# A change to a kernel

A Trainium2 kernel in raw Bass. Each change is traced through the code before it is run; then its result is given, and at the end why.

## The inputs

From the reference program:

~~~python
D_MODEL = 2048
BATCH = 1
SEQ = 512
DEPTH = 2
DEC_BATCH = 8
DEC_SEQ = 4
PAST_LEN = 1024
PAGE_SIZE = 128
N_EVEN = (DEPTH + 1) // 2
N_ODD = DEPTH // 2
WINDOW = 128
HD_A = 64
H_A = (D_MODEL // 2) // HD_A
H_A_KV = max(1, H_A // 8)
G_A = H_A // H_A_KV
W_A = H_A * HD_A
NUM_BUCKETS = 32
MAX_DISTANCE = 128
H_B = 4
DV_B = (D_MODEL // 2) // H_B
DK_B = DV_B // 2
W_B = H_B * DV_B
GLA_RANK = 16
GLA_TAU = 16.0
GLA_CHUNK = 64
H_C = 8
DK_C = D_MODEL // H_C
DV_C = 2 * DK_C
W_C = H_C * DV_C
RET_CHUNK = 128
ROPE_BASE = 10000.0
EPS = 1e-6
NEG_INF = -1e30
EVEN_SPLITS = (W_A, H_A_KV * HD_A, H_A_KV * HD_A, W_A, H_B * DK_B, H_B * DK_B, W_B, W_B, GLA_RANK)
ODD_SPLITS = (H_C * DK_C, H_C * DK_C, W_C, W_C)
kernel_name = "hybrid_swa_gla_retention_decode_step"
_drawn_inputs = setup_inputs
def setup_inputs(seed: int = 0) -> dict:
    key = jax.random.key(seed)
    ks = iter(jax.random.split(key, 32))
    def nrm(shape, scale=1.0):
        return jax.random.normal(next(ks), shape, jnp.float32) * scale
    def gain(shape):
        return 1.0 + nrm(shape, 0.02)
    w_buf = min(WINDOW, PAST_LEN)
    d_in_even = sum(EVEN_SPLITS)
    d_in_odd = sum(ODD_SPLITS)
    return {
        "x_prompt": nrm((BATCH, SEQ, D_MODEL)),
        "x_sample": nrm((DEC_BATCH, DEC_SEQ, D_MODEL)),
        "cache_swa_k": nrm((N_EVEN, DEC_BATCH, w_buf, H_A_KV, HD_A)),
        "cache_swa_v": nrm((N_EVEN, DEC_BATCH, w_buf, H_A_KV, HD_A)),
        "state_gla": nrm((N_EVEN, DEC_BATCH, H_B, DK_B, DV_B), 0.5),
        "state_ret": nrm((N_ODD, DEC_BATCH, H_C, DK_C, DV_C), 0.5),
        "c_prompt": nrm((BATCH, D_MODEL)),
        "c_sample": nrm((DEC_BATCH, D_MODEL)),
        "rel_bias": nrm((NUM_BUCKETS, H_A), 0.5),
        "ada_w_even": nrm((N_EVEN, D_MODEL, 3 * D_MODEL), 0.5 * D_MODEL ** -0.5),
        "ada_b_even": nrm((N_EVEN, 3 * D_MODEL), 0.02),
        "norm_g_even": gain((N_EVEN, D_MODEL)),
        "w_in_even": nrm((N_EVEN, D_MODEL, d_in_even), D_MODEL ** -0.5),
        "w_lr_even": nrm((N_EVEN, GLA_RANK, H_B * DK_B), GLA_RANK ** -0.5),
        "b_lr_even": nrm((N_EVEN, H_B * DK_B), 0.02),
        "qn_g_even": gain((N_EVEN, HD_A)),
        "kn_g_even": gain((N_EVEN, HD_A)),
        "sinks_even": nrm((N_EVEN, H_A), 0.5),
        "gla_g_even": gain((N_EVEN, DV_B)),
        "w_out_even": nrm((N_EVEN, W_A + W_B, D_MODEL), (W_A + W_B) ** -0.5),
        "ada_w_odd": nrm((N_ODD, D_MODEL, 3 * D_MODEL), 0.5 * D_MODEL ** -0.5),
        "ada_b_odd": nrm((N_ODD, 3 * D_MODEL), 0.02),
        "norm_g_odd": gain((N_ODD, D_MODEL)),
        "w_in_odd": nrm((N_ODD, D_MODEL, d_in_odd), D_MODEL ** -0.5),
        "ret_g_odd": gain((N_ODD, DV_C)),
        "w_out_odd": nrm((N_ODD, W_C, D_MODEL), W_C ** -0.5),
    }
def setup_inputs(seed=0):
    import zlib
    import numpy as np
    out = dict(_drawn_inputs(seed))
    spreads = {}
    factors = {'rel_bias': 5.401,
     'b_lr_even': 6.316,
     'qn_g_even': 174.958,
     'sinks_even': 200.0,
     'gla_g_even': 8.0,
     'norm_g_odd': 2.81,
     'ret_g_odd': 70.353}
    for name, (base, spread) in spreads.items():
        noise = np.random.default_rng([zlib.crc32(name.encode()), seed]).standard_normal(out[name].shape)
        drawn = base * np.exp(spread * noise) if base else spread * noise
        out[name] = __import__('jax').numpy.asarray(drawn.astype(out[name].dtype))
    for name, factor in factors.items():
        out[name] = (out[name] * factor).astype(out[name].dtype)
    return out
~~~

## The kernel

This version passes the check below. Parts that the changes do not touch are left out, as marked.

~~~python
from contextlib import ExitStack
import math
import numpy as np
import concourse.bass as bass
from concourse import mybir
ALU = mybir.AluOpType
ACT = mybir.ActivationFunctionType
AX = mybir.AxisListType.X
F32 = mybir.dt.float32
F32R = mybir.dt.float32r
D = 2048
KT = D // 128
SEQ, NB, NQ = 512, 8, 4
NS = NB * NQ
T = SEQ + NS
HALF = T // 2
# ... lines 17 to 20 left out
C_QB, C_KB, C_VB, C_GB, C_LR = 2304, 2816, 3328, 4352, 5376
C_QC, C_KC, C_VC, C_GC = 0, 2048, 4096, 8192
HA, HB, HC = 16, 4, 8
# ... lines 24 to 32 left out
PAIRS = ((C_VC, 512, 0, 4), (C_VC, 512, 256, 6), (C_QC, 256, 0, 0), (C_KC, 256, 0, 2), (C_GC, 512, 0, 8), (C_GC, 512, 256, 10))
# ... lines 34 to 97 left out
def build(nc, I, O, C):
    ctx = ExitStack()
    with ctx:
        def sb(name, shape, dt=F32):
            return ctx.enter_context(nc.sbuf_tensor(name, shape, dt))
        def sem(name):
            return ctx.enter_context(nc.semaphore(name))
        ds = bass.ds
        ident, ones = sb("ident", [128, 128]), sb("ones", [128, 128])
# ... lines 107 to 114 left out
        def over(name, shape, dt, at):
            return nc.alloc_sbuf_tensor_at(name, shape, dt, offset=at)
        wh_at = here()
        WH = sb("W_hi", [128, 2, KT, 128], F32R)
        wl_at = here()
        WL = sb("W_lo", [128, 2, KT, 128], F32R)
        ah_at = here()
        AH = sb("act_hi", [128, KT, T], F32R)
# ... lines 123 to 135 left out
        def u(at, *shape, base=None):
            n = int(np.prod(shape))
            v = (U if base is None else base)[:, at:at + n]
# ... lines 139 to 144 left out
        AD = ctx.enter_context(nc.psum_tensor("AD", [128, 512], F32))
        X = ctx.enter_context(nc.psum_tensor("X", [128, 5, 512], F32))
# ... lines 147 to 203 left out
        TH = over("mixed_act_hi", [128, 3, 8, HALF], F32R, r3_at)
# ... lines 205 to 208 left out
        rstd1, tk1, ts1, G1 = (u(at, *shape, base=U2) for at, shape in
                               ((0, (T,)), (544, (2, 512)), (1568, (KT, NS)), (2080, (KT, 9))))
        s1, s2 = (rb[:, at:at + 1024].rearrange("p (k n) -> p k n", k=8) for at in (0, 1024))
        DST = [rb[:, at:at + 2 * T].rearrange("p (e t) -> p e t", e=2) for at in (2048, 3136, 4352)]
        p2, p3 = rb[:, 5440:5984], rb[:, 5984:6528]
        cos, sin = rb[:, 6528:7072], rb[:, 7072:7616]
        def w_hi(pos):
            sl = UNIT_SLOT[pos]
            return WH[:, 1 - sl // 2, 8 * (sl % 2):8 * (sl % 2) + 8]
        def w_lo(pos):
            sl = UNIT_SLOT[pos]
            return WL[:, 1 - sl // 2, 8 * (sl % 2):8 * (sl % 2) + 8]
# ... lines 221 to 225 left out
        WLf = over("W_lo_plain", [128, 2 * KT * 128], F32, wl_at)
        R3q = R3[:, :, :].rearrange("p (q e) t -> p q e t", q=4)
        Gt, Vt, QK, Ot = ((R3q[:, 0], ALf[:, 2]), (R3q[:, 2], ALf[:, 1]), (R3q[:, 1], ALf[:, 0]), (R3q[:, 3], ALf[:, 3]))
        KTKs, KTK, CTs = AHf[:, 4352:4608], AHf[:, 4608:5632].rearrange("p (t n) -> p t n", t=4), AHf[:, 5632:6144]
# ... lines 230 to 235 stand in the diff
        r1 = u(3036, T)
        smp1 = u(4256, NS)
        SB = [u(1024 * b, 2, 512, base=U2) if b < 4 else u(4328 + 1024 * (b - 4), 2, 512) for b in range(NB)]
        SQ = [Vt[h % 2] if h < HC - 1 else u(0, 4, T, base=U2) for h in range(HC)]
# ... lines 240 to 246 left out
        def step_banks(x):
            return (X[:, 0, :], X[:, 1, :], X[:, 2, :], X[:, 3, :]) if quad(x) else (X[:, 4, :], AD[:, :]) * 2
        def step_updates(x, part):
            return [(part // 2, g) for g in range(4) if not quad(x) and g // 2 == part % 2 or quad(x) and part % 2 == 0]
        RAOFF = [0, 512, 896, 1152]
# ... lines 252 to 275 left out
        B = {}
        for new, old, used in (
                ("c_vt", "b_vt", 4), ("c_kt", "b_kt", 4), ("c_sc", "b_at", 4), ("c_st", "b_dS", 4),
                ("c_so", "b_sr", 4), ("c_co", "b_so", 4), ("c_o", "b_o", 8), ("c_ms", "b_ms", 4),
                ("c_up", "b_ssb", 16), ("p_done01", "a_sc", 8), ("c_ctv", "a_ptV", 16), ("c_ra", "b_atm", 4),
                ("c_qp", "b_qk", 12), ("c_km", "b_kdm", 16), ("c_upv", "b_sup", 32), ("c_ssq", "b_sq1", 4),
                ("c_gate", "b_gate", 8), ("t_sum", "b_la", 8), ("t_lo", "b_dif", 4), ("p_rot", "a_qn", 8),
                ("c_cta", "b_vta", 16), ("c_kta", "b_kta", 16), ("c_cst", "b_ln", 8), ("c_sr", "b_src", 4),
# ... lines 284 to 289 left out
        c_g, c_t, c_m = ((s[f"c_{n}0"], s[f"c_{n}1"]) for n in "gtm")
# ... lines 291 to 297 left out
        class Chain:
            def __init__(self, eng, sm):
                self.eng, self.sm, self.base, self.total, self.k, self.per = eng, sm, 0, 0, 0, None
            def loop(self, i, per):
                assert self.per is None
# ... lines 303 to 319 left out
        def _(sp):
            def load(n, par, src, cols=128):
                if not isinstance(n, int) or n >= 2:
                    sp.wait_ge(s["lo"], n - 1)
                sp.dma_start(slot[par][:, :, 0:cols], src).then_inc(wld[par], 16)
# ... lines 325 to 363 left out
            with sp.Fori(0, HB) as h:
                src = (ds(h * 128 + C_QB, 128), ds(h * 128 + C_KB, 128), ds(h * 256 + C_VB, 128),
# ... lines 366 to 374 left out
            for p in range(NP):
                c0, per, off, _ = PAIRS[p % 6]
                for i in range(2):
# ... lines 378 to 385 left out
                    at = c0 + per * (p // 6) + off + 128 * i
                    sp.dma_start(slot[1 - i], wio[:, :, at:at + 128]).then_inc(p_raw[i], 16)
            def head_in(h, what, at, dst, sm):
                for n in range(3):
                    sp.wait_ge(p_st[n], B_st[n] + 32 * (h + 1))
                sp.dma_start(dst, proj_d[h, at:at + 4].rearrange("k p t -> p k t")).then_inc(sm, 16)
            def table_in(h):
                sp.dma_start(RTt[h % 2], C["ret"][h]).then_inc(c_t[h % 2], 16)
# ... lines 394 to 397 left out
            def state_out(h, kk):
                sp.wait_ge(s["c_cst"], B["c_cst"] + 2 * h + kk + 1)
                sp.dma_start(O[5][0, 0, h, 128 * kk:128 * kk + 128], CST[:, kk]).then_inc(s["c_pst"], 16)
# ... lines 401 to 427 left out
            for h in range(HC):
# ... lines 429 to 432 left out
                if n < HC:
# ... lines 434 to 444 left out
                    else:
                        sp.wait_ge(s["c_kta"], B["c_kta"] + 5 * h)
# ... lines 447 to 488 left out
        def _(pool):
# ... lines 490 to 497 left out
            for a, b, src in ((0, 48, be), (48, 96, bo), (96, 112, ge), (112, 128, go)):
                pool.dma_start(vr[a:b, :], src).then_inc(s["vld"], 16)
            for a, b, src in ((0, 16, I["c_prompt"][0].rearrange("(r c) -> r c", c=128)),
                              (16, 18, I["gla_g_even"][0].rearrange("(r c) -> r c", c=128)),
                              (18, 22, I["ret_g_odd"][0].rearrange("(r c) -> r c", c=128))):
                pool.dma_start(vr2[a:b, :], src).then_inc(s["vld"], 16)
# ... lines 504 to 506 left out
            for dst, src in ((sel[:, :], C["sel"]), (ones[:, :], C["ones"])):
                pool.dma_start(dst, src).then_inc(s["vld"], 16)
# ... lines 509 to 536 left out
            for k, src in ((6, I["cache_swa_k"]), (7, I["cache_swa_v"])):
                pool.dma_start(O[k][0][:, 0:WIN - NQ], src[0][:, NQ:WIN]).then_inc(s["swa_st"], 16)
# ... lines 539 to 586 left out
            def out_product(w, src, dst):
                def load(m, j):
                    pool.dma_start(resb[:, j], src[ds(m * 2 + j, 1)].rearrange("k p t -> p (k t)")).then_inc(rld[j], 16)
                def store(m, j):
                    if w < 2:
                        wait_for(s["wy"], m * 2 + (16 * w + j + 1))
                        y = R3[:, ds(m * 2 + j, 1), :].rearrange("p k t -> p (k t)") if w == 0 else yst[:, j]
                        pool.dma_start(dst[ds(m * 2 + j, 1)].rearrange("k p t -> p (k t)"), y).then_inc(yst_s[j], 16)
# ... lines 595 to 696 left out
        def _(act):
# ... lines 698 to 702 left out
            def split_hi(n, par):
# ... lines 704 to 708 left out
                A(WH[:, par], first_raw if isinstance(n, int) and n < 2 else slot[par], ACT.Copy).then_inc(s["hi"], 1)
            def evac(n, c, dst, func=ACT.Copy):
                (act.wait_ge if isinstance(n, int) else wait_for)(s["half"], n * 2 + (c + 1))
                return A(dst, PJ[:, c, 0:HALF], func).then_inc(s["ev"], 1)
# ... lines 713 to 724 left out
            def first_rows(unit):
# ... lines 726 to 728 left out
                A(arow0[:, unit % 2], AD[:, 0:256] if unit % 2 == 0 else X[:, 4, 0:256], ACT.Copy).then_inc(s["ad_rows"], 1)
# ... lines 730 to 734 left out
            def first_norm(p):
                for k in (2 * p, 2 * p + 1):
                    act.wait_ge(s["tset"], k + 1)
                    A(AH[:, k, 0:SEQ], tk[:, k % 2], ACT.Identity, bias=mod[0][:, k, 0:1]).then_inc(s["hi_t"], 1)
                act.wait_ge(s["sset0"], p + 1)
                A(AH[:, 2 * p:2 * p + 2, SEQ:T], hs0[:, p % 2], ACT.Copy).then_inc(s["hs_t0"], 1)
# ... lines 741 to 771 left out
            def ada_rows(unit):
                act.wait_ge(s["ad_done"], unit)
                A(arow, AD[:, 0:256], ACT.Copy).then_inc(s["ad_rows"], 1)
            def first_pair_hi(i):
                act.wait_ge(p_raw[i], 16)
                act.wait_ge(s["half"], 2 * (N_W0 + KT - 1 + i))
                A(WH[:, 1 - i], slot[1 - i], ACT.Copy).then_inc(s["p_hi"], 1)
# ... lines 779 to 782 left out
            def norm1():
# ... lines 784 to 788 left out
                for k in range(KT):
# ... lines 790 to 797 left out
                    A(AH[:, k], RB[:, k], ACT.Copy).then_inc(s["hi_t"], 1)
# ... lines 799 to 906 left out
            def gla_rstd(h, bank=0):
                act.wait_ge(s["b_ms"], h * 1 + 1)
                rsqrt_mean(sq0, bank, 256).then_inc(s["b_rb"], 1)
            def mixed_hi(w, k):
# ... lines 911 to 918 left out
                A(AH[:, k], mixed_tile(w, k), ACT.Copy).then_inc(s["m_hi"], 1)
# ... lines 920 to 1044 left out
            def mixed_hi_t(j):
# ... lines 1046 to 1049 left out
                if j < 3:
                    dst = TH[:, (0, 1, 2)[j]]
                else:
                    act.wait_ge(s["p_done01"], B["p_done01"] + 6)
                    dst = AH[:, 0:8, HALF:T]
                A(dst, (RB[:, 0:8, 0:HALF], RB[:, 0:8, HALF:T], RB[:, 8:16, HALF:T], RB[:, 8:16, 0:HALF])[j], ACT.Copy)\
                    .then_inc(s["t_hi"], 1)
            def pair01_evac(p):
                order = ((0, 0, PJ[:, 0]), (0, 1, PJ[:, 1]), (1, 0, X[:, 0]), (1, 1, X[:, 1])) if p == 0 else \
                    ((0, 1, X[:, 3]), (1, 1, AD), (0, 0, X[:, 2]), (1, 0, X[:, 4]))
                for n, (e, c, bank) in enumerate(order):
                    act.wait_ge(s["p_done01"], B["p_done01"] + 4 * p + n + 1)
                    A(DST[p][:, e, c * HALF:(c + 1) * HALF], bank[:, 0:HALF], ACT.Copy).then_inc(s["p_ev01"], 1)
# ... lines 1063 to 1086 left out
            for p in range(2, NP):
# ... lines 1088 to 1099 left out
                act.wait_ge(s["p_free"], freed(p) + 3)
                A(DST[p % 3][:, 0, 0:HALF], PJ[:, 0, 0:HALF], ACT.Copy).then_inc(s["p_c11"], 1)
                pair_hi(p, 6)
                if p + 1 < NP:
                    pair_hi(p + 1, 0)
# ... lines 1105 to 1113 stand in the diff
                RT = RTt[h % 2]
# ... lines 1115 to 1130 stand in the diff
                    act.wait_ge(s["c_pst"], 32 * h)
                A(CST[:, kk], X[:, kk, :], ACT.Copy).then_inc(s["c_cst"], 1)
            def head_rstd(h):
                act.wait_ge(s["c_ms"], B["c_ms"] + h + 1)
                if h > 0:
# ... lines 1136 to 1138 left out
                else:
                    A(r1[:, 0:HALF], AD[:, 0:HALF], ACT.Ln, bias=eps[:, 0:1], scale=1.0 / 512).then_inc(s["c_rs"], 1)
# ... lines 1141 to 1143 left out
            def output_copied(h, e):
# ... lines 1145 to 1147 left out
                A(Ot[h % 2][:, e, 0:SEQ], (X[:, 2, :], X[:, 3, :], AD[:, :], X[:, 0, :])[e], ACT.Copy).then_inc(s["c_oe"], 1)
# ... lines 1149 to 1158 left out
                act.wait_ge(s["c_oe"], B["c_oe"] + 4 * h + 4)
                A(SQ[h], Ot[h % 2], ACT.Square).then_inc(s["c_sq"], 1)
            values_out(0)
            keys_out(0)
            for n in range(3):
# ... lines 1164 to 1169 stand in the diff
                    head_rstd(h - 1)
                state_copied(h, 1)
                output_copied(h, 0)
                output_copied(h, 1)
                if final:
# ... lines 1175 to 1201 left out
        def _(dve):
            link = Chain(dve, s["v_chain"])
            V = nc.vector
            TT, TS, STT = V.tensor_tensor, V.tensor_scalar, V.scalar_tensor_tensor
            def split_lo(n, par):
                dve.wait_ge(s["hi"], n + 1)
                raw_w = first_raw if isinstance(n, int) and n < 2 else slot[par]
                TT(WL[:, par], raw_w, WH[:, par].bitcast(F32), ALU.subtract).then_inc(s["lo"], 1)
# ... lines 1210 to 1222 left out
            def first_mod(unit):
                at = 2 * (unit // 2) + KT * (unit % 2)
                dve.wait_ge(s["ad_sel"], unit + 1)
                src = (AD[:, 256:288] if unit % 2 == 0 else X[:, 4, 256:288]).rearrange("p (a b) -> p a b", b=16)[:, :, 0:9]
                TT(mod[0][:, at:at + 2, :], src,
                   vecT[:, at:at + 2].unsqueeze(2).to_broadcast([128, 2, 9]), ALU.add).then_inc(s["ad_ev"], 1)
            def first_norm(p):
                two = slice(2 * p, 2 * p + 2)
# ... lines 1231 to 1234 left out
                for k in (2 * p, 2 * p + 1):
                    if k >= 2:
                        dve.wait_ge(s["nl"], k - 1)
                    STT(tk[:, k % 2], R3[:, k, 0:SEQ], G[:, k, 0:1], rstd[:, 0:SEQ], ALU.mult, ALU.mult).then_inc(s["tset"], 1)
# ... lines 1239 to 1246 left out
                for k in (2 * p, 2 * p + 1):
                    dve.wait_ge(s["hi_t"], k + 1)
                    STT(AL[:, k, 0:SEQ], tk[:, k % 2], mod[0][:, k, 0:1], AH[:, k, 0:SEQ].bitcast(F32),
                        ALU.add, ALU.subtract).then_inc(s["nl"], 1)
                dve.wait_ge(s["hs_t0"], p + 1)
                TT(AL[:, two, SEQ:T], hh, AH[:, two, SEQ:T].bitcast(F32), ALU.subtract).then_inc(s["nls0"], 1)
            x_tile(0)
            dve.wait_ge(s["vec_ps"], 3)
            link(V.tensor_copy(vecT[:, :], AD[:, 0:128]))
            link(V.tensor_copy(vecT2[:, :], AD[:, 128:152]))
            link(V.tensor_copy(craw[:, :, 0], AD[:, 128:144]))
            V.tensor_copy(craw[:, :, 1:9], AD[:, 256:384].rearrange("p (b k) -> p k b", b=NB)).then_inc(s["vec_sb"], 1)
# ... lines 1259 to 1285 left out
            def first_pair_lo(i):
                dve.wait_ge(s["p_hi"], i + 1)
                TT(WL[:, 1 - i], slot[1 - i], WH[:, 1 - i].bitcast(F32), ALU.subtract).then_inc(s["p_lo"], 1)
            def second_pair_lo(sl):
                dve.wait_ge(s["p_hi"], 2 + (1, 3, 2, 4)[sl])
                TT(w_lo(sl), w_raw(sl // 2, sl % 2), w_hi(sl).bitcast(F32), ALU.subtract).then_inc(s["p_lo"], 1)
            def norm1():
# ... lines 1293 to 1298 left out
                def low(k):
                    dve.wait_ge(s["hi_t"], KT + k + 1)
                    TT(AL[:, k], RB[:, k], AH[:, k].bitcast(F32), ALU.subtract).then_inc(s["nl"], 1)
                for k in range(KT):
                    if k >= 2:
                        dve.wait_ge(s["n_tile"], B["n_tile"] + k - 1)
                    STT(tk1[:, k % 2], R3[:, k, 0:SEQ], G1[:, k, 0:1], rstd1[:, 0:SEQ], ALU.mult, ALU.mult).then_inc(s["tset"], 1)
# ... lines 1306 to 1328 left out
            STT(kn, QT, vecT2[:, 23:24], E, ALU.mult, ALU.mult).then_inc(s["kn_ready"], 1)
# ... lines 1330 to 1348 left out
            def maxima(i, e):
# ... lines 1350 to 1356 left out
                TS(nm, mx, sk2[:, e:e + 1], -1.0, ALU.max, ALU.mult).then_inc(s["a_mxd"], 1)
# ... lines 1358 to 1362 left out
            def pair_of_heads(i, first=False):
# ... lines 1364 to 1384 left out
                STT(QN, QT, qg8, E, ALU.mult, ALU.mult).then_inc(s["a_qn"], 1)
# ... lines 1386 to 1408 left out
            TS(nm, mx, skrow, -1.0, ALU.max, ALU.mult).then_inc(s["s_vec"], 1)
# ... lines 1410 to 1438 left out
            def gla_head(h, first):
# ... lines 1440 to 1443 left out
                STT(LAt.rearrange("p a b -> p (a b)"), X[:, 0, :], 0.0, T1[:, 0:SEQ], ALU.min, ALU.subtract).then_inc(s["b_la"], 1)
                STT(LAs[0:NS], X[0:NS, 1, 0:128], 0.0, T2[0:NS, 0:128], ALU.min, ALU.subtract).then_inc(s["b_la"], 1)
# ... lines 1446 to 1470 left out
                TT(T1[:, SEQ:T].rearrange("p (b t) -> p b t", t=NQ), blast[:, 8:16].unsqueeze(2).to_broadcast([128, NB, NQ]),
                   bs, ALU.subtract).then_inc(s["b_dif"], 1)
                link(V.tensor_copy(ebl[:, 0:8], EBP[:, 0:SEQ].rearrange("p (c t) -> p c t", t=64)[:, :, 63]))
                link(V.tensor_copy(ebl[:, 8:16], EBP[:, SEQ:T].rearrange("p (b t) -> p b t", t=NQ)[:, :, NQ - 1]))
                STT(BP[:, 0], QS if first else BP[:, 0], 128.0 ** -0.5, EBP, ALU.mult, ALU.mult).then_inc(s["b_qk"], 1)
# ... lines 1476 to 1495 left out
                for c in range(8):
# ... lines 1497 to 1501 left out
                    else:
                        dve.wait_ge(s["b_st"], h * 8 + c)
                        STT(ST[:, c], ST[:, c - 1], ebl[:, c:c + 1], dS, ALU.mult, ALU.add).then_inc(s["b_st"], 1)
# ... lines 1505 to 1515 left out
            def mixed_lo(w, k):
                dve.wait_ge(s["m_hi"], KT * w + k + 1)
                TT(AL[:, k], mixed_tile(w, k), AH[:, k].bitcast(F32), ALU.subtract).then_inc(s["nl"], 1)
# ... lines 1519 to 1532 left out
            def out_product(w, base, l):
# ... lines 1534 to 1536 left out
                def updated(n, half):
                    for x in range(16):
                        if n == STEP[x]:
                            for kk, g in step_updates(x, 2 * half) + step_updates(x, 2 * half + 1):
                                b = 4 * ((x + 1) % 2) + g
                                dve.wait_ge(s["c_up"], B["c_up"] + 8 * x + 4 * kk + g + 1)
                                STT(SB[b][:, kk], SB[b][:, kk], g4[:, step_head(x):step_head(x) + 1], step_banks(x)[g],
                                    ALU.mult, ALU.add).then_inc(s["c_upv"], 1)
                def tiles(m, first=False, last=False):
                    for j in range(2):
# ... lines 1547 to 1565 left out
                        STT(y[:, 0:HALF], acc[:, 0, 0:HALF], eps[:, 6:7], resb[:, j, 0:HALF], ALU.mult, ALU.add).then_inc(s["ev"], 1)
# ... lines 1567 to 1598 left out
            def act_lo(j):
                dve.wait_ge(s["t_hi"], B["t_hi"] + j + 1)
                dst, hi, x = ((TLa[:, 0], TH[:, 0], A11), (TLb[:, 0], TH[:, 1], A12), (TLb[:, 1], TH[:, 2], A22),
                              (AL[:, 0:8, HALF:T], AH[:, 0:8, HALF:T], A21))[j]
                TT(dst, x, hi.bitcast(F32), ALU.subtract).then_inc(s["t_lo"], 1)
# ... lines 1604 to 1622 left out
            def pair_lo(p, pos):
                dve.wait_ge(s["p_hi"], made(p) + UNIT_MADE[pos])
                TT(w_lo(pos), w_src[pos], w_hi(pos).bitcast(F32), ALU.subtract).then_inc(s["p_lo"], 1)
# ... lines 1626 to 1634 left out
            def rotate2(p):
                x1, x2 = DST[p % 3][:, 0], DST[p % 3][:, 1]
                link(TT(x2, x2, cos, ALU.mult))
                TT(x1, x1, p2, ALU.subtract)
                TT(x2, x2, p3, ALU.add).then_inc(s["p_rot"], 1)
            t1 = link(TT(A11, A11, A12, ALU.subtract))
            dve.sem_inc(s["t_sum"], 1)
            TT(A12, A12, A22, ALU.subtract).then_inc(s["t_sum"], 1)
# ... lines 1643 to 1650 left out
            TT(A21, A21, A22, ALU.subtract).then_inc(s["t_sum"], 1)
# ... lines 1652 to 1655 left out
            bank_a, bank_b, bank_c = PJ[:, 0, 0:HALF], PJ[:, 1, 0:HALF], AD[:, 0:HALF]
            for p in range(2, NP):
# ... lines 1658 to 1667 left out
                TT(d0[:, HALF:T], bank_b, d1[:, 0:HALF], ALU.subtract).then_inc(s["p_ev"], 1)
# ... lines 1669 to 1673 left out
                TT(d1[:, HALF:T], bank_b, d1[:, 0:HALF], ALU.subtract).then_inc(s["p_ev"], 1)
# ... lines 1675 to 1677 left out
                TT(d1[:, HALF:T], d1[:, HALF:T], bank_c, ALU.subtract).then_inc(s["p_ev"], 1)
# ... lines 1679 to 1682 left out
                TT(d1[:, 0:HALF], bank_b, d1[:, 0:HALF], ALU.subtract).then_inc(s["p_ev"], 1)
# ... lines 1684 to 1688 left out
                TT(d0[:, HALF:T], bank_c, d0[:, HALF:T], ALU.subtract).then_inc(s["p_ev"], 1)
                if p + 1 < NP:
                    pair_lo(p + 1, 1)
            def scores_masked(h):
                RT = RTt[h % 2]
# ... lines 1694 to 1703 stand in the diff
                dve.wait_ge(s["c_qp"], B["c_qp"] + h)
                for kk in range(2):
                    TT(qi[:, kk], QK[h % 2][:, kk, SEQ:T], RT[:, T:T + NS], ALU.mult)
                link(V.memset(qpad_flat, 0.0))
                for kk in range(2):
                    last = V.tensor_copy(qpad_flat[:, 256 * kk:256 * kk + 252].rearrange("p (b u) -> p b u", u=36)[:, :, 0:NQ],
                                         qi[:, kk, 0:28].rearrange("p (b t) -> p b t", t=NQ))
                    last = V.tensor_copy(qpad_flat[:, 256 * kk + 252:256 * kk + 256], qi[:, kk, 28:32])
# ... lines 1712 to 1716 left out
            def rows_lo(h):
                dve.wait_ge(s["c_vs"], B["c_vs"] + 2 * h + 2)
                TT(KVl[:, 0:512], CTs[0:NS], KVh[:, 0:512].bitcast(F32), ALU.subtract).then_inc(s["c_km"], 1)
                TT(KVl[:, 512:768], KTKs[0:NS], KVh[:, 512:768].bitcast(F32), ALU.subtract).then_inc(s["c_km"], 1)
            def gate(h, e):
                dve.wait_ge(s["c_rs"], B["c_rs"] + 3 * h + 3)
                dve.wait_ge(c_g[h % 2], 16 * (h // 2 + 1))
# ... lines 1724 to 1740 stand in the diff
                if final:
                    split_lo(N_WA, N_WA % 2)
                for e in range(4):
                    if h > 0:
                        gate(h - 1, e)
                if final:
                    for k in range(4):
                        mixed_lo(1, k)
                    dve.wait_ge(s["c_o"], B["c_o"] + 4 * HC)
                    split_lo(N_WA + 1, (N_WA + 1) % 2)
                    head_sums(h)
# ... lines 1752 to 1758 stand in the diff
            V.memset(KVf, 0.0).then_inc(s["c_km"], 1)
            for k in range(8, KT):
                if k == 12:
                    dve.wait_ge(c_m[1], 32 * (HC // 2))
# ... lines 1763 to 1768 left out
        def _(pe):
# ... lines 1770 to 1775 left out
            def product_half(n, par, c, ready=None, between=(), free=False, read=None):
                if c == 0:
                    pe.wait_ge(s["lo"], n + 1)
                if not (isinstance(n, int) and n == 0):
                    pe.wait_ge(s["ev"], (n if read is None else read) * 2 + (c - 1))
                for k in range(KT):
                    if ready is not None and c == 0:
                        pe.wait_ge(s["nl"], ready + k + 1)
                    for a, (w, x) in enumerate(((WH, AH), (WH, AL), (WL, AH))):
# ... lines 1785 to 1793 left out
            def sum_rows(lhs, src, banks=(0, 1)):
                for c in range(2):
                    last = mm(X[:, banks[c], 0:HALF], lhs, src[:, c * HALF:(c + 1) * HALF], start=True, stop=True)
                return last
            def ada_rows(w, bank):
                for k in range(KT):
                    g = 32 * (k % 4)
                    last = mm(bank[g:g + 32, 0:256], cs[:, 9 * k:9 * k + 32], w[:, k], start=(k < 4), stop=(k >= KT - 4),
                              tile_position=(0, g))
                last.then_inc(s["ad_done"], 1)
            def ada_select(unit, rows, bank):
                pe.wait_ge(s["ad_rows"], unit)
                for e in range(2):
                    last = mm(bank[:, 256 + 16 * e:256 + 16 * e + 9], rows[:, 128 * e:128 * e + 128], sel[:, 0:9],
# ... lines 1808 to 1818 left out
            def ada_slab(i, sl):
# ... lines 1820 to 1822 left out
                ada_rows(slab[sl], AD if sl == 0 else X[:, 4])
            def ada_slabs_select(i):
                for sl in range(2):
                    ada_select(i * 2 + (sl + 1), arow0[:, sl], AD if sl == 0 else X[:, 4])
            def first_products(p):
                pe.wait_ge(s["nls0"], p + 1)
                for k in (2 * p, 2 * p + 1):
                    pe.wait_ge(s["nl"], k + 1)
                    for n, acc in ((0, PJ), (1, X)):
                        for c in range(2):
                            for a, (w, x) in enumerate(((WH, AH), (WH, AL), (WL, AH))):
# ... lines 1834 to 1840 left out
            tr(AD[:, 0:128], vr).then_inc(s["vec_ps"], 1)
            tr(AD[:, 128:152], vr2[0:24], 24).then_inc(s["vec_ps"], 1)
            tr(AD[:, 256:384], vc).then_inc(s["vec_ps"], 1)
# ... lines 1844 to 1850 left out
            for i in range(1, 8):
# ... lines 1852 to 1854 left out
                if i == 1:
                    pe.wait_ge(s["sqd"], KT + 1)
                    sum_rows(ones[:, :], ssum).then_inc(s["ms"], 1)
# ... lines 1858 to 1908 left out
            def scores(i, kv):
# ... lines 1910 to 1913 left out
                for b in range(4):
                    for e in range(2):
                        r = slice(64 * e, 64 * e + 64)
                        bank = X[:, 2 * e + b // 2, (b % 2) * 256:(b % 2) * 256 + 256]
# ... lines 1918 to 1948 left out
            def sample_scores():
# ... lines 1950 to 1952 left out
                for p in range(4):
                    for e in range(2):
                        for kv in range(2):
# ... lines 1956 to 1959 left out
                            at = (p % 2) * 160
# ... lines 1961 to 2017 left out
            def gla_row_sums(h):
                pe.wait_ge(s["b_sq1"], h * 1 + 1)
                if h < HB - 1:
                    pe.wait_ge(s["b_sup"], h * 8 + 4)
                    sum_rows(ones[:, :], sq0).then_inc(s["b_ms"], 1)
                else:
                    pe.wait_ge(s["b_oe"], h * 2 + 2)
                    sum_rows(ones[:, :], sq0, banks=(3, 4)).then_inc(s["b_ms"], 1)
# ... lines 2026 to 2112 left out
            def out_product(w, base, ready):
                p0, p1 = base % 2, (base + 1) % 2
                def updates(n, part):
                    for x in range(16):
                        if n == STEP[x]:
                            for kk, g in step_updates(x, part):
                                pe.wait_ge(s["c_vs"], B["c_vs"] + 2 * HC + x + 1)
                                pe.wait_ge(sld[4 * ((x + 1) % 2) + g], B_sld[4 * ((x + 1) % 2) + g] + 16 * (HC + (x + 1) // 2))
                                if x > 0 or kk > 0:
                                    pe.wait_ge(s["c_upv"], B["c_upv"] + 8 * x + 4 * kk + g + 1 - (4 if quad(x) else 2))
# ... lines 2123 to 2125 left out
                                r = slice(32 * g, 32 * g + 12)
                                mm(step_banks(x)[g], STK[r, 512 + 128 * kk:640 + 128 * kk], STK[r, 0:512], start=True, stop=True)\
                                    .then_inc(s["c_up"], 1)
                def beside(r, j):
# ... lines 2130 to 2132 left out
                    at = [lambda part=part: updates(n, part) for part in range(4)]
                    return at if w == 1 else [both(lambda: transposed(r, j), at[0])] + at[1:]
# ... lines 2135 to 2150 left out
            sum_rows(ones[:, :], wsum).then_inc(s["ms"], 1)
            pe.wait_ge(s["rb"], 2)
            pe.wait_ge(s["p_lo"], 2)
            for k in range(KT):
                pe.wait_ge(s["nl"], 2 * KT + k + 1)
                for i, acc in ((0, PJ), (1, X)):
                    for c in range(2):
                        for a, (w, x) in enumerate(((WH, AH), (WH, AL), (WL, AH))):
# ... lines 2159 to 2164 left out
            for i, c, bank in ((0, 1, X[:, 3]), (1, 1, AD), (0, 0, X[:, 2]), (1, 0, X[:, 4])):
                for k in range(KT):
                    if c == 1 and k % 8 == 0:
                        pe.wait_ge(s["p_lo"], 2 + (1, 3, 2, 4)[2 * i + k // 8])
                    for a, (w, x) in enumerate(((WH, AH), (WH, AL), (WL, AH))):
                        last = mm(bank[:, 0:HALF], w[:, 1 - i, k], x[:, k, c * HALF:(c + 1) * HALF],
# ... lines 2171 to 2174 left out
            unit_act = ((AH[:, 0:8, 0:HALF], AL[:, 0:8, 0:HALF]), (TH[:, 2], TLb[:, 1]), (AH[:, 8:16, 0:HALF], AL[:, 8:16, 0:HALF]),
                        (TH[:, 1], TLb[:, 0]), (TH[:, 0], TLa[:, 0]), (AH[:, 0:8, HALF:T], AL[:, 0:8, HALF:T]),
                        (AH[:, 8:16, HALF:T], AL[:, 8:16, HALF:T]))
            unit_bank = (PJ[:, 0], PJ[:, 1], PJ[:, 0], PJ[:, 1], AD, PJ[:, 1], AD)
            for p in range(2, NP):
                for pos in range(7):
# ... lines 2181 to 2201 left out
                    for k in range(8):
                        for a, (w, x) in enumerate(((hi, xh), (hi, xl), (lo, xh))):
# ... lines 2204 to 2206 left out
            def values_transposed(h):
                V = Vt[h % 2]
                pe.wait_ge(c_v[h % 2], B_v[h % 2] + 16 * (h // 2 + 1))
                for t in range(4):
# ... lines 2211 to 2216 left out
                    bank = (X[:, 1], X[:, 2], X[:, 3], AD)[t]
                    for e in range(4):
                        last = tr(bank[:, 128 * e:128 * e + 128], V[:, e, 128 * t:128 * t + 128])
                    last.then_inc(s["c_vt"], 1)
            def sample_values_transposed(h):
# ... lines 2222 to 2225 left out
                last.then_inc(s["c_vt"], 1)
            def keys_turned(h):
                K = QK[h % 2][:, 2:4]
                pe.wait_ge(c_q[h % 2], B_q[h % 2] + 16 * (h // 2 + 1))
                for x in range(2):
# ... lines 2231 to 2254 stand in the diff
                        last.then_inc(s["c_sc"], 1)
                for kk in range(2):
                    last = mm(AD[0:NS, 256:256 + NS], q[:, 2 + kk, SEQ:T], q[:, kk, SEQ:T], start=(kk == 0), stop=(kk == 1))
                last.then_inc(s["c_sc"], 1)
# ... lines 2259 to 2268 stand in the diff
                    pe.wait_ge(sld[b], B_sld[b] + 16 * (h + 1))
                if b0 == 0:
                    pe.wait_ge(s["c_kta"], B["c_kta"] + 5 * h + 5)
                    pe.wait_ge(s["c_ra"], B["c_ra"] + 5 * h + 5)
                    pe.wait_ge(s["c_qp"], B["c_qp"] + h + 1)
                    mm(X[0:NS, 4, :], RATs[0:NS], CTs[0:NS], start=True, stop=False, tile_position=(0, 0))
                for kk in range(2):
                    for b in range(b0, b0 + 4):
                        g = 32 * (b % 4)
                        last = mm(X[g:g + 32, 4, :], Qpad[:, kk, b], SB[b][:, kk], start=(0 < b < 4 and kk == 0),
                                  stop=(b >= 4 and kk == 1), tile_position=(0, g))
                last.then_inc(s["c_so"], 1)
            def head_norm(h):
                pe.wait_ge(s["c_ssq"], B["c_ssq"] + h + 1)
                if h < HC - 1:
                    sum_rows(ones[:, :], SQ[h][:, 0], banks=(2, 3)).then_inc(s["c_ms"], 1)
                else:
                    pe.wait_ge(s["c_oe"], B["c_oe"] + 4 * h + 3)
                    pe.wait_ge(s["c_coe"], B["c_coe"] + h + 1)
                    mm(AD[:, 0:HALF], ones[:, :], SQ[h][:, 0, 0:HALF], start=True, stop=True)
                    mm(X[:, 4, 0:HALF], ones[:, :], SQ[h][:, 0, HALF:T], start=True, stop=True).then_inc(s["c_ms"], 1)
            def head_output(h, e):
                if e == 0:
                    pe.wait_ge(s["c_ra"], B["c_ra"] + 5 * h + 5)
                    if h > 0:
                        pe.wait_ge(s["c_rs"], B["c_rs"] + 3 * h - 1)
# ... lines 2295 to 2303 stand in the diff
                for e in range(4):
                    last = mm(X[:, 4, NS * e:NS * e + NS], SR[:, 128 * e:128 * e + 128], sel[:, :], start=True, stop=True)
                last.then_inc(s["c_co"], 1)
            def first_tiles(j, k0, k1):
# ... lines 2308 to 2314 left out
                for k in range(k0, k1):
                    if j == 0:
                        pe.wait_ge(s["nl"], 3 * KT + k + 1)
                    for c in range(2):
                        for a, (w, x) in enumerate(((WH, AH), (WH, AL), (WL, AH))):
# ... lines 2320 to 2357 left out
def kernel(**inputs):
# ... lines 2359 to 2369 left out
    outs = [nc.dram_tensor(f"out_{i}", shape, F32, kind="ExternalOutput").ap() for i, shape in enumerate(_OUTS)]
# ... lines 2371 to 2373 left out
~~~

## The check

Each version is built for the chip and then run in the instruction-level simulator with its race detector on. The run must end, and the outputs must be finite and agree with the reference within bounds. A version can fail by a data race, a semaphore race, a deadlock, NaN or inf, wrong values, a read of memory that it has not written, or a refusal by the build. The simulator fills memory that was never written with NaN and refuses most reads of bytes that still belong to an earlier tile.

## Change 1, to the kernel above

~~~diff
--- before.py
+++ after.py
@@ -230,6 +230,21 @@
         qpad_flat = AHf[:, 6144:6656]
         Qpad = qpad_flat.rearrange("p (k b t) -> p k b t", k=2, b=NB)
         CT = AHf[:, 6656:8704].rearrange("p (t n) -> p t n", t=4)
+        AHr, WHr, WLr = (t[:, :, :].rearrange("p k t -> p (k t)") if t is AH else t[:, :, :, :].rearrange("p s k n -> p (s k n)")
+                         for t in (AH, WH, WL))
+        CTh, KTKh = (AHr[:, at:at + 4 * n].rearrange("p (t n) -> p t n", t=4) for at, n in ((6656, 512), (4608, 256)))
+        CTl, KTKl = (AHr[:, at:at + 4 * n].rearrange("p (t n) -> p t n", t=4) for at, n in ((0, 512), (2048, 256)))
+        RATh, RATl = WLr[:, 2048:3456], WHr[:, 0:1408]
+        RPARTS = ((slice(0, 1152), slice(0, 1152), 3), (slice(1152, 1280), slice(1280, 1408), 4))
+        VBANK = (X[:, 1, :], X[:, 2, :], X[:, 3, :], AD[:, :])
+        def in_parts(h):
+            return h < HC - 1
+        def cta(h, n):
+            return B["c_cta"] + 7 * h + n
+        def ctv(h, n):
+            return B["c_ctv"] + 10 * h + n
+        def value_free(h, t):
+            return (s["c_ctv"], ctv(h, t + 1)) if in_parts(h) else (s["c_cta"], cta(h, t + 1))
         RAT, RATs = WLf[:, 0:1280], WLf[:, 1280:1280 + NS]
         CST, SR, qi = u(0, 2, 512), u(1614, 512), u(2126, 2, NS)
         RTt = (u(1024, RT_W), u(2190, RT_W))
@@ -1105,9 +1120,9 @@
                     pair_hi(p + 1, 1)
             pair_silu(NP - 1)
             def values_out(h):
-                for t in (0, 2):
+                for t in range(4):
                     act.wait_ge(s["c_vt"], B["c_vt"] + 5 * h + t + 1)
-                    A(CT[:, t], X[:, 1 + t // 2 * 2, :], ACT.Copy).then_inc(s["c_cta"], 1)
+                    A((CTh if in_parts(h) else CT)[:, t], VBANK[t], ACT.Copy).then_inc(s["c_cta"], 1)
                 act.wait_ge(s["c_vt"], B["c_vt"] + 5 * h + 5)
                 A(CTs[0:NS], X[0:NS, 4, :], ACT.Copy).then_inc(s["c_cta"], 1)
             def keys_out(h):
@@ -1115,16 +1130,20 @@
                 act.wait_ge(c_t[h % 2], 16 * (h // 2 + 1))
                 for t in range(4):
                     act.wait_ge(s["c_kt"], B["c_kt"] + 3 * h + t // 2 + 1)
-                    A(KTK[:, t], X[:, t // 2, (t % 2) * 256:(t % 2) * 256 + 256], ACT.Copy,
+                    A((KTKh if in_parts(h) else KTK)[:, t], X[:, t // 2, (t % 2) * 256:(t % 2) * 256 + 256], ACT.Copy,
                       scale=RT[:, T + NS + NB + t:T + NS + NB + t + 1]).then_inc(s["c_kta"], 1)
                 act.wait_ge(s["c_kt"], B["c_kt"] + 3 * h + 3)
                 A(KTKs[0:NS], X[0:NS, 4, 0:256], ACT.Copy, scale=RT[0:NS, T + NS + NB + 5:T + NS + NB + 6]).then_inc(s["c_kta"], 1)
             def rows_hi(h):
-                act.wait_ge(s["c_cta"], B["c_cta"] + 3 * h + 3)
+                act.wait_ge(s["c_cta"], cta(h, 5))
                 act.wait_ge(s["c_kta"], B["c_kta"] + 5 * h + 5)
                 act.wait_ge(s["kv_out"], 80 * h)
                 A(KVh[:, 0:512], CTs[0:NS], ACT.Copy).then_inc(s["c_vs"], 1)
                 A(KVh[:, 512:768], KTKs[0:NS], ACT.Copy).then_inc(s["c_vs"], 1)
+            def masked_hi(h):
+                for src, dst, n in RPARTS:
+                    act.wait_ge(s["c_ra"], B["c_ra"] + 5 * h + n)
+                    A(RATh[:, dst], RAT[:, src], ACT.Copy).then_inc(s["c_cta"], 1)
             def state_copied(h, kk):
                 act.wait_ge(s["c_st"], B["c_st"] + 2 * h + kk + 1)
                 if h > 0:
@@ -1164,6 +1183,8 @@
                 act.wait_ge(p_st[n], B_st[n] + 16 * (NP // 3))
             for h in range(HC):
                 final = h == HC - 1
+                if in_parts(h):
+                    masked_hi(h)
                 rows_hi(h)
                 state_copied(h, 0)
                 if h > 0:
@@ -1694,10 +1715,16 @@
                 dve.wait_ge(c_t[h % 2], 16 * (h // 2 + 1))
                 if h == 0:
                     dve.wait_ge(s["p_free"], freed(NP))
+                    for zeros in (RATh[:, 1152:1280], RATl[:, 1152:1280]):
+                        link(TS(zeros, ones[:, :], 0.0, None, ALU.mult))
                 for t, (src, done) in enumerate(((X[:, 2, 0:512], 1), (X[:, 3, 0:384], 2), (AD[:, 0:256], 3), (X[:, 3, 384:512], 2))):
                     dve.wait_ge(s["c_sc"], B["c_sc"] + 3 * h + done)
                     TT(RAT[:, RAOFF[t]:RAOFF[t] + SEQ - 128 * t], src, RT[:, 0:SEQ - 128 * t], ALU.mult).then_inc(s["c_ra"], 1)
                 TT(RATs[0:NS], AD[0:NS, 256:256 + NS], RT[0:NS, SEQ:T], ALU.mult).then_inc(s["c_ra"], 1)
+            def masked_lo(h):
+                for i, (src, dst, n) in enumerate(RPARTS):
+                    dve.wait_ge(s["c_cta"], cta(h, 6 + i))
+                    TT(RATl[:, dst], RAT[:, src], RATh[:, dst].bitcast(F32), ALU.subtract).then_inc(s["c_ctv"], 1)
             def queries_padded(h):
                 RT = RTt[h % 2]
                 dve.wait_ge(c_q[h % 2], B_q[h % 2] + 16 * (h // 2 + 1))
@@ -1724,17 +1751,26 @@
                 o = Ot[h % 2][:, e]
                 link(STT(o, o, vecT2[:, 18 + e:19 + e], r1, ALU.mult, ALU.mult))
                 TT(o, o, Gt[h % 2][:, e], ALU.mult).then_inc(s["c_gate"], 1)
-            def values_copied(h):
-                for t in (1, 3):
-                    dve.wait_ge(s["c_vt"], B["c_vt"] + 5 * h + t + 1)
-                    V.tensor_copy(CT[:, t], X[:, 2, :] if t == 1 else AD[:, :]).then_inc(s["c_ctv"], 1)
-            values_copied(0)
+            def values_lo(h):
+                for t in range(4):
+                    dve.wait_ge(s["c_cta"], cta(h, t + 1))
+                    TT(CTl[:, t], VBANK[t], CTh[:, t].bitcast(F32), ALU.subtract).then_inc(s["c_ctv"], 1)
+            def keys_lo(h):
+                dve.wait_ge(c_t[h % 2], 16 * (h // 2 + 1))
+                for t in range(4):
+                    dve.wait_ge(s["c_kta"], B["c_kta"] + 5 * h + t // 2 * 2 + 2)
+                    STT(KTKl[:, t], X[:, t // 2, (t % 2) * 256:(t % 2) * 256 + 256], RTt[h % 2][:, T + NS + NB + t:T + NS + NB + t + 1],
+                        KTKh[:, t].bitcast(F32), ALU.mult, ALU.subtract).then_inc(s["c_ctv"], 1)
+            values_lo(0)
+            keys_lo(0)
             for n in range(3):
                 dve.wait_ge(p_st[n], B_st[n] + 16 * (NP // 3))
             for h in range(HC):
                 final = h == HC - 1
                 scores_masked(h)
                 queries_padded(h)
+                if in_parts(h):
+                    masked_lo(h)
                 if h > 0:
                     head_sums(h - 1)
                 rows_lo(h)
@@ -1752,7 +1788,9 @@
                     for k in range(4, 8):
                         mixed_lo(1, k)
                 else:
-                    values_copied(h + 1)
+                    if in_parts(h + 1):
+                        values_lo(h + 1)
+                        keys_lo(h + 1)
             for e in range(4):
                 gate(HC - 1, e)
             dve.wait_ge(s["c_gate"], B["c_gate"] + 4 * HC)
@@ -2231,24 +2269,24 @@
                     if x == 0 and h > 0:
                         pe.wait_ge(s["c_oe"], B["c_oe"] + 4 * h)
                     elif x == 1:
-                        pe.wait_ge(s["c_cta"], B["c_cta"] + 3 * h + 1)
+                        pe.wait_ge(*value_free(h, 0))
                     for t in (2 * x, 2 * x + 1):
                         for kk in range(2):
                             last = tr(X[:, x, (t % 2) * 256 + 128 * kk:(t % 2) * 256 + 128 * kk + 128], K[:, kk, 128 * t:128 * t + 128])
                     last.then_inc(s["c_kt"], 1)
             def sample_keys_turned(h):
-                pe.wait_ge(s["c_cta"], B["c_cta"] + 3 * h + 3)
+                pe.wait_ge(s["c_cta"], cta(h, 5))
                 for kk in range(2):
                     last = tr(X[0:NS, 4, 128 * kk:128 * kk + 128], QK[h % 2][:, 2 + kk, SEQ:T])
                 last.then_inc(s["c_kt"], 1)
             def head_scores(h):
                 q = QK[h % 2]
-                pe.wait_ge(s["c_ctv"], B["c_ctv"] + 2 * h + 1)
+                pe.wait_ge(*value_free(h, 1))
                 for t, out in ((0, X[:, 2, 0:512]), (1, X[:, 3, 0:384]), (3, X[:, 3, 384:512]), (2, AD[:, 0:256])):
                     if t == 1:
-                        pe.wait_ge(s["c_cta"], B["c_cta"] + 3 * h + 2)
+                        pe.wait_ge(*value_free(h, 2))
                     elif t == 2:
-                        pe.wait_ge(s["c_ctv"], B["c_ctv"] + 2 * h + 2)
+                        pe.wait_ge(*value_free(h, 3))
                     for kk in range(2):
                         last = mm(out, q[:, 2 + kk, 128 * t:128 * t + 128], q[:, kk, 128 * t:SEQ], start=(kk == 0), stop=(kk == 1))
                     if t in (0, 3):
@@ -2259,10 +2297,14 @@
             def head_state(h, kk):
                 if kk == 0:
                     pe.wait_ge(s["c_kta"], B["c_kta"] + 5 * h + 4)
-                    pe.wait_ge(s["c_cta"], B["c_cta"] + 3 * h + 2)
-                    pe.wait_ge(s["c_ctv"], B["c_ctv"] + 2 * h + 2)
+                    pe.wait_ge(*value_free(h, 3))
+                    if in_parts(h):
+                        pe.wait_ge(s["c_ctv"], ctv(h, 8))
+                pairs = ((KTKh, CTh), (KTKh, CTl), (KTKl, CTh)) if in_parts(h) else ((KTK, CT),)
                 for t in range(4):
-                    last = mm(X[:, kk, :], KTK[:, t, 128 * kk:128 * kk + 128], CT[:, t], start=(t == 0), stop=(t == 3))
+                    for i, (k, v) in enumerate(pairs):
+                        last = mm(X[:, kk, :], k[:, t, 128 * kk:128 * kk + 128], v[:, t],
+                                  start=(t == 0 and i == 0), stop=(t == 3 and i == len(pairs) - 1))
                 last.then_inc(s["c_st"], 1)
             def sample_outputs(h, b0):
                 for b in range(b0, b0 + 4):
@@ -2295,9 +2337,18 @@
                 elif e == 3:
                     pe.wait_ge(s["c_cst"], B["c_cst"] + 2 * h + 1)
                 bank = (X[:, 2], X[:, 3], AD, X[:, 0])[e]
-                for t in range(4):
-                    last = mm(bank[:, 128 * t:SEQ], CT[:, t, 128 * e:128 * e + 128],
-                              RAT[:, RAOFF[t]:RAOFF[t] + SEQ - 128 * t], start=(t == 0), stop=(t == 3))
+                if in_parts(h):
+                    if e == 0:
+                        pe.wait_ge(s["c_ctv"], ctv(h, 10))
+                    for t in range(4):
+                        c0 = min(128 * t, 256)
+                        for i, (v, m) in enumerate(((CTh, RATh), (CTh, RATl), (CTl, RATh))):
+                            last = mm(bank[:, c0:SEQ], v[:, t, 128 * e:128 * e + 128], m[:, RAOFF[t]:RAOFF[t] + SEQ - c0],
+                                      start=(t == 0 and i == 0), stop=(t == 3 and i == 2))
+                else:
+                    for t in range(4):
+                        last = mm(bank[:, 128 * t:SEQ], CT[:, t, 128 * e:128 * e + 128],
+                                  RAT[:, RAOFF[t]:RAOFF[t] + SEQ - 128 * t], start=(t == 0), stop=(t == 3))
                 last.then_inc(s["c_o"], 1)
             def sample_columns(h):
                 pe.wait_ge(s["c_sr"], B["c_sr"] + h + 1)
~~~

### Trace

1. Hunks in diff order.
   - Views. `CTh` AHr 6656:8704, `KTKh` 4608:5632, `CTl` 0:2048, `KTKl` 2048:3072, `RATh` WLr 2048:3456, `RATl` WHr 0:1408; helpers `RPARTS`, `VBANK`, `in_parts`, `cta`, `ctv`, `value_free`.
   - ACT `values_out`: four tiles instead of two. `keys_out`: target changes. `rows_hi`: wait changes. `masked_hi`: new, two `c_cta` increments, called first in the head loop.
   - DVE: zeros at h=0, new `masked_lo`, `values_lo`, `keys_lo`; `values_copied` removed.
   - PE: waits in `keys_turned`, `sample_keys_turned`, `head_scores`, `head_state`; three products per tile in `head_state` and `head_output`.

2. Extents. AH holds 16*544 = 8704 columns and WH, WL 2*16*128 = 4096 each. `CTh` ends at 8704, `RATh` at 3456. `CTh` and `KTKh` are byte-identical with `CT` and `KTK`. KTKs 4352:4608, CTs 5632:6144 and qpad 6144:6656 stay clear of `CTl` and `KTKl`. RAT and RATs end at 1312 in WL, below 2048. The placement of KVf is left out; STK is used during the last output products while WH and WL are refilled, and no printed line places it in these ranges.

3. Semaphore counts. `c_cta` per head: five in `values_out`, two in `masked_hi`, so 7h holds. `values_out(0)` gives 1..5, `masked_hi(0)` 6, 7; head 3 gives 22..26, then 27, 28; head 7 gives 50..54 with no masks. `c_ctv` per head: 4 values, 4 keys, 2 masks. `values_lo(0)` 1..4, `keys_lo(0)` 5..8, `masked_lo(0)` 9, 10; head 3 31..40; head 6 ends at 70; head 7 none. `ctv(h, 8)` and `ctv(h, 10)` therefore name the keys and the masks. Each semaphore has one incrementing engine in the printed lines, so no second source can meet a wait.

4. Can ACT and DVE read one PSUM bank at once? The Trainium skill's PSUM page makes even read against read on one bank and quadrant a collision. Values: DVE waits `cta(h, t + 1)`, ACT has left bank t. Keys: tiles 0 and 1 share X[:,0]; DVE waits `5 * h + t // 2 * 2 + 2`, that is 2 for t = 0, 1 and 4 for t = 2, 3. Both ACT reads of a bank finish before DVE starts.

5. Can PE overwrite a bank that DVE still reads? X[:,1]: `keys_turned` x=1 waits `value_free(h, 0)` = ctv 1. X[:,2], X[:,3], AD: `head_scores` waits tiles 1, 2, 3 before its first write to each. X[:,0] and X[:,1] keys: `head_state` kk=0 waits `ctv(h, 8)`, which covers kk=1 as well. Head 7 has only ACT as reader and `value_free` turns to `cta(7, t + 1)`. For `head_state(7)` the wait c_kta 5h+4 covers the keys and cta 4 the values.

6. Mask layout. RAT tiles sit at 0, 512, 896, 1152 with widths 512, 384, 256, 128. RPARTS copies 0:1152 in place and 1152:1280 to 1280:1408. For t=3, c0 = min(384, 256) = 256, and the slice is 1152:1408: 128 zeros, then the tile. Those zeros land in bank columns 256:384, the data in 384:512. For t=2, 896:1152 is 256 wide. The first product (t=0, i=0) starts over the full bank, so later ones add.
   Are the zeros written before PE reads? The two `TS` into RATh and RATl at 1152:1280 run in `scores_masked(0)`, and `ctv(0, 10)` follows on DVE. No later mask write touches 1152:1280. Closed.

7. Is RAT complete when `masked_hi` reads it? `c_ra` 5h+3 follows tiles 0..2, 5h+4 tile 3. `masked_lo` waits cta 6 and 7, which contain those waits, so the same-engine read of RAT has a semaphore path. RAT of h+1 is written by DVE after `masked_lo(h)`, which waited for ACT's reads.

8. Could a refill hit parts still read by PE? `CTl`, `KTKl`, `RATh` and `RATl` are rewritten only after c_vt, c_kt or c_sc of the next head. The old CT, KTK and RAT relied on the same PE sequence; the unseen PE main loop holds it, and matmuls complete in program order by the tensor engine page. ACT's rewrite of `CTh` also has to follow DVE's read of it: PE waited ctv 4 in `head_scores` and ctv 8 in `head_state` of that head, ahead of the next c_vt.

9. First head. `CTl` covers AH tiles 0..3, read in the pair phase through unit_act. `values_lo(0)` waits c_cta, ACT waited c_vt, and the values were transposed after the pair products, or CT in tiles 12 to 15 would collide with pos 6. The zeros in WH and WL come after `p_free` freed(NP) and after those same waits. The source `ones` is loaded at the kernel start.

10. Last head. `mixed_hi(1, k)` writes AH tiles 0..7 and `split_lo(N_WA, ...)` one half of WL. RAT, in WL half 0, is read until c_o reaches 4*HC, so that early split must be half 1, where `RATh` lies. Is head 6 done with it? DVE runs `scores_masked(7)` and `head_sums(6)` before it. ACT's final block follows `state_copied(7, 1)`, whose c_st comes from PE after head 6's outputs. Head 7 uses only the plain views.

11. Deadlock. DVE `keys_lo(h + 1)` needs ACT `keys_out(h + 1)`, which needs PE `keys_turned(h + 1)`; that needs c_oe 4(h+1) and ctv(h+1, 1), the latter given just before by DVE. Does the earlier gate(h-1) need anything after `keys_turned`? ACT's `head_rstd(h - 1)` stands before `output_copied(h, 0)`, so c_oe implies it. Does PE reach `head_norm(h)` first? Its c_ssq comes after `scores_masked(h + 1)` and ACT gets to `head_rstd(h)` only after `state_copied(h + 1, 0)`, which needs the keys already. In `masked_lo(h)`, DVE waits for the first ACT item of head h, which needs only c_ra. No cycle in the printed lines.

12. Legality and value. `TT` and `STT` take one PSUM input; outputs are SBUF. Every f32r operand is produced by ACT or DVE into an F32R view, and no f32r operand is fed from a plain write. `keys_lo` forms x*scale - hi with the same scale column `T + NS + NB + t` as ACT, so hi + lo restores the value; its RT table is awaited by `c_t`. Three products drop only lo*lo, as in the projections.

13. Weighing: no printed line shows a fault. The riskiest new access is DVE's second read of the key banks X[:,0] and X[:,1], closed by `t // 2 * 2 + 2` on one side and `ctv(h, 8)` on the other. What remains open is unseen: other users of WH and low AH, and any left-out wait on the renumbered semaphores. The forecast is a pass.

Verdict before the run: it passes the check (chance of passing: 82 in 100).

### Result

The version passed the check.

## Why change 1 passed

A near version read memory that it had not written, or went out of bounds:

~~~text
RuntimeError: Attempt to read data for sbuf tensor W_lo_plain_55 (id: 29) accessed memory that's potentially conflicting with
  - W_lo (line 102, 
~~~

From that version to this one:

~~~diff
--- before.py
+++ after.py
@@ -1716,6 +1716,6 @@
                 if h == 0:
                     dve.wait_ge(s["p_free"], freed(NP))
-                    V.memset(RATh[:, 1152:1280].bitcast(F32), 0.0)
-                    link(TS(RATl[:, 1152:1280], RAT[:, 0:128], 0.0, None, ALU.mult))
+                    for zeros in (RATh[:, 1152:1280], RATl[:, 1152:1280]):
+                        link(TS(zeros, ones[:, :], 0.0, None, ALU.mult))
                 for t, (src, done) in enumerate(((X[:, 2, 0:512], 1), (X[:, 3, 0:384], 2), (AD[:, 0:256], 3), (X[:, 3, 384:512], 2))):
                     dve.wait_ge(s["c_sc"], B["c_sc"] + 3 * h + done)
~~~

The fragile place is the 128 zero columns at 1152:1280 of `RATh` and `RATl`. `head_output` widens tile t=3 to `c0 = min(128 * t, 256)`, so it reads 1152:1408, and `RPARTS` never fills 1152:1280. Something must write the zeros once, and where it does so, as here, by a VectorE `TS` that multiplies a float source by 0.0, that source must already be finite and owned.

The passing version uses `link(TS(zeros, ones[:, :], 0.0, None, ALU.mult))` for both views. `ones` was filled by a load at kernel start, so 0.0 times it is zero.

The near version took `RAT[:, 0:128]` as its source. `RAT` is a slice of `WLf`, the tensor `W_lo_plain` laid over `W_lo`. At h=0 those lines stand before the first `TT(RAT[...` write, so the bytes were last written under the name `W_lo`. The message names this: a read of `W_lo_plain_55` conflicting with `W_lo`. Of the differing lines only that operand reads through this view. The deciding rule, that in most reads, this `TS` source among them, bytes must be read as the tensor that last wrote them, comes from the message and the check's statement. The near version's `V.memset(RATh[:, 1152:1280].bitcast(F32), 0.0)` also differs.

On a chip. No chip run of this version is shown, and a pass in the simulator leaves that open.

The trace in hindsight. The forecast was right. Steps 6 and 9 decide it: the zeros precede `ctv(0, 10)`, and "The source `ones` is loaded at the kernel start", though the danger of another source was not named. In step 2, "RAT and RATs end at 1312 in WL" holds: `RATs = WLf[:, 1280:1280 + NS]` with NS = 32 gives 1312, and the extents 8704, 4096 and 3456 recount. The counts 7 and 10 per head also recount. Steps 2, 8, 9, 10 and 11 rest partly on left-out lines: the KVf placement, the PE main loop and the waits of the last head. The pass settles those doubts for the simulator only.

To carry over. When a change zeroes padding by multiplying a source by 0.0, check that the source was already written under the tensor name it is read by; a view laid over another tensor's bytes does not qualify before its own first write.
